# A change to a kernel

A Trainium2 kernel in Tile for eight cores. Each change is traced through the code before it is run; then its result is given, and at the end why.

## The inputs

From the reference program:

~~~python
D_MODEL = 1024
BATCH = 1
SEQ = 512
DEPTH = 1
MEM_LEN = 256
CHUNK = 128
A_GROUPS = 8
A_WIDTH = D_MODEL
A_GROUP_DIM = A_WIDTH // A_GROUPS
SB_HEADS = 8
SB_HEAD_DIM = D_MODEL // SB_HEADS
SB_WIDTH = SB_HEADS * SB_HEAD_DIM
Q_BLOCK = 128
MEM_HEADS = 4
MEM_HEAD_DIM = 128
MEM_WIDTH = MEM_HEADS * MEM_HEAD_DIM
N_EXPERTS = 64
TOP_K = 8
N_GROUPS = 8
TOPK_GROUPS = 4
EXPERT_HIDDEN = 256
SHARED_HIDDEN = 256
ROUTED_SCALE = 2.5
MOE_BLOCK = 256
LN_EPS = 1e-5
ALPHA = (2 * DEPTH) ** 0.25
BETA = (8 * DEPTH) ** -0.25
IN_WIDTH = 2 * A_WIDTH + 3 * SB_WIDTH + 2 * D_MODEL
kernel_name = "hybrid_gmlp_stickbreak_mem_moe_deepnorm"
~~~

The reference program's inputs, by name, type and shape, before any split over the cores:

~~~text
x: bfloat16 [1, 512, 1024]
mem: bfloat16 [1, 256, 1024]
ln_in_g: bfloat16 [1024]
ln_in_b: bfloat16 [1024]
w_in: bfloat16 [1, 1024, 7168]
b_in: bfloat16 [1, 7168]
ln_v_g: bfloat16 [1, 1024]
ln_v_b: bfloat16 [1, 1024]
w_spatial: bfloat16 [1, 8, 128, 128]
b_spatial: bfloat16 [1, 8, 128]
w_out: bfloat16 [1, 1024, 1024]
ln1_g: bfloat16 [1, 1024]
ln1_b: bfloat16 [1, 1024]
w_mem_q: bfloat16 [1, 1024, 512]
w_mem_kv: bfloat16 [1, 1024, 1024]
w_mem_o: bfloat16 [1, 512, 1024]
ln2_g: bfloat16 [1, 1024]
ln2_b: bfloat16 [1, 1024]
w_router: bfloat16 [1, 1024, 64]
router_bias: bfloat16 [1, 64]
w_exp_gate: bfloat16 [1, 64, 1024, 256]
w_exp_up: bfloat16 [1, 64, 1024, 256]
w_exp_down: bfloat16 [1, 64, 256, 1024]
w_sh_gate: bfloat16 [1, 1024, 256]
w_sh_up: bfloat16 [1, 1024, 256]
w_sh_down: bfloat16 [1, 256, 1024]
ln3_g: bfloat16 [1, 1024]
ln3_b: bfloat16 [1, 1024]
~~~

## The kernel

This version passes the check below.

~~~python
import contextlib
import concourse.bass as bass
from concourse import mybir
from concourse import masks
F32 = mybir.dt.float32
BF = mybir.dt.bfloat16
U32 = mybir.dt.uint32
I32 = mybir.dt.int32
AF = mybir.ActivationFunctionType
ALU = mybir.AluOpType
AX = mybir.AxisListType.X
CH = ("core_a", "core_b", "hbm")
GR = [list(range(8))]
ALPHA = 2.0 ** 0.25
EPS = 1e-5
BIG = 60000.0
INFLIGHT = 1280 * 1024
NW = 23
LNEXP = "natural_log_exp_and_others"
EXPTANH = "exp_and_others"
def input_shard_spec():
    return {
        "w_spatial": (None, CH, None, None),
        "b_spatial": (None, CH, None),
        "ln_v_g": (None, CH),
        "ln_v_b": (None, CH),
        "w_mem_kv": (None, None, CH),
        "w_exp_gate": (None, CH, None, None),
        "w_exp_up": (None, CH, None, None),
        "w_exp_down": (None, CH, None, None),
    }
def kernel(tc, ins, outs):
    nc = tc.nc
    with contextlib.ExitStack() as st:
        aps = {k: v[tuple(slice(None) for _ in v.shape)] for k, v in ins.items()}
        st.enter_context(tc.manual_schedule())
        _body(tc, nc, aps, outs[0], st)
def _body(tc, nc, ins, out, st):
    V, S, G, T = nc.vector, nc.scalar, nc.gpsimd, nc.tensor
    const = st.enter_context(tc.sbuf_pool(name="const", bufs=1))
    wts = st.enter_context(tc.sbuf_pool(name="wts", bufs=1))
    sb = st.enter_context(tc.sbuf_pool(name="sb", bufs=1))
    dram = st.enter_context(tc.tile_pool(name="dram", bufs=1, space=bass.MemoryType.DRAM))
    ps = st.enter_context(tc.psum_pool(name="ps", bufs=8))
    w4 = st.enter_context(tc.sbuf_pool(name="w4", bufs=NW))
    def psf(n=512):
        return ps.tile([128, n], F32, tag="ps", name="psf")
    def psb(n=1024):
        return ps.tile([128, n], BF, tag="ps", name="psb")
    def warm(n):
        p = psf()
        for _ in range(n):
            T.matmul(out=p[:].rearrange("p (a b) -> p a b", a=4), lhsT=ones[:], rhs=ones[:].unsqueeze(1).to_broadcast([128, 4, 128]), start=True, stop=True)
    def wtile(shape):
        return w4.tile(shape, BF, tag="w4", name="w4")
    X2d = dram.tile([640, 1024], BF, name="X2d")
    ACC = [dram.tile([640, 1024], BF, name="ACC%d" % i) for i in range(2)]
    allo = dram.tile([512, 1024], BF, name="allo")
    x = ins["x"][0]
    x_sb = sb.tile([128, 4, 1024], BF, tag="s8a", name="x_sb")
    for tt in range(4):
        nc.sync.dma_start(out=x_sb[:, tt, :], in_=x[tt * 128:(tt + 1) * 128, :])
    S.preload_act_table_set(LNEXP)
    ones = const.tile([128, 128], BF, name="ones")
    V.memset(ones[:], 1.0)
    neg1 = const.tile([128, 128], BF, name="neg1")
    V.memset(neg1[:], -1.0)
    ident = const.tile([128, 128], BF, name="ident")
    masks.make_identity(nc, ident[:])
    rows = const.tile([16, 128], BF, name="rows")
    for i, nm in enumerate(["ln_in_g", "ln_in_b"]):
        nc.gpsimd.dma_start(out=rows[8 * i:8 * i + 8, :], in_=ins[nm].rearrange("(k p) -> k p", p=128))
    rowsb = const.tile([8, 128], BF, name="rowsb")
    negL = const.tile([128, 128], BF, name="negL")
    G.affine_select(out=negL[:], in_=neg1[:], pattern=[[-1, 128]], compare_op=ALU.is_ge, fill=0.0, base=0, channel_multiplier=1)
    ust = const.tile([128, 128], BF, name="ust")
    G.affine_select(out=ust[:], in_=ones[:], pattern=[[1, 128]], compare_op=ALU.is_gt, fill=0.0, base=0, channel_multiplier=-1)
    ioti = const.tile([128, 128], I32, name="ioti")
    G.iota(ioti[:], pattern=[[1, 128]], base=0, channel_multiplier=0)
    pI = const.tile([128, 2], I32, name="pI")
    G.iota(pI[:, 0:1], pattern=[[0, 1]], base=0, channel_multiplier=1)
    halfr = const.tile([1, 128], BF, name="halfr")
    V.memset(halfr[:], 0.5)
    eps = const.tile([128, 1], F32, name="eps")
    V.memset(eps[:], EPS)
    pid = nc.partition_id()
    b_in7 = ins["b_in"][0].rearrange("(s n) -> s n", s=7)
    nc.gpsimd.dma_start(out=rowsb[0:7, :], in_=b_in7[:, bass.ds(pid * 128, 128)])
    nc.gpsimd.dma_start(out=rowsb[7:8, :], in_=ins["ln_v_g"])
    brow = const.tile([1, 2, 128], BF, name="brow")
    nc.gpsimd.dma_start(out=brow[:], in_=b_in7[1:5:3, bass.ds(pid * 128, 128)].unsqueeze(0))
    bsr = const.tile([1, 128], BF, name="bsr")
    nc.gpsimd.dma_start(out=bsr[:], in_=ins["b_spatial"][0])
    chain = []
    def big(out, in_):
        d = nc.sync.dma_start(out=out, in_=in_)
        size = 2
        for n in out.shape:
            size *= n
        total = size
        for prev, psize in reversed(chain):
            total += psize
            if total > INFLIGHT:
                tc.add_manual_dep(d.ins, prev.ins.name, mybir.DependencyInfo(mybir.DependencyClass.Sync, mybir.DependencyReason.DATA), reason="load order")
                break
        chain.append((d, size))
    xo = sb.tile([128, 512], BF, name="xo")
    memm = sb.tile([128, 4096], BF, tag="s8e", name="memm")
    mem_sb = memm[:, 0:2048].rearrange("p (m d) -> p m d", m=2)
    w_in = ins["w_in"][0]
    SEC = (1, 0, 3, 2, 4, 5, 6)
    win = [wtile([128, 8, 2, 128]) for _ in range(4)]
    def wsec(s, k):
        i = SEC.index(s)
        return win[i // 2][:, k, i % 2, :]
    big(out=mem_sb, in_=ins["mem"][0].rearrange("(m p) d -> p m d", p=128))
    for i, s_ in enumerate(SEC):
        nc.sync.dma_start(out=win[i // 2][:, :, i % 2, :], in_=w_in[:, bass.ds(pid * 128 + s_ * 1024, 128)].rearrange("(k p) n -> p k n", p=128))
    wsp = sb.tile([128, 128], BF, name="wsp")
    for h in range(2):
        nc.sync.dma_start(out=xo[h * 64:(h + 1) * 64, :], in_=x[bass.ds(pid * 64, 64), h * 512:(h + 1) * 512])
    nc.sync.dma_start(out=wsp[:], in_=ins["w_spatial"][0, 0])
    lvb = const.tile([128, 128], BF, name="lvb")
    nc.sync.dma_start(out=lvb[:], in_=ins["ln_v_b"][0].partition_broadcast(128))
    pairm = const.tile([128, 128], F32, name="pairm")
    for h in range(2):
        G.tensor_add(out=pairm[:, h * 64:(h + 1) * 64], in0=ident[:, 0:64], in1=ident[:, 64:128])
    G.tensor_scalar_mul(out=pairm[:], in0=pairm[:], scalar1=0.5)
    BCN = ["ln_in_g", "ln_in_b", "ln1_g", "ln1_b", "ln2_g", "ln2_b", "ln3_g", "ln3_b"]
    rows8 = const.tile([16, 512], BF, name="rows8")
    for v, nm in enumerate(BCN):
        src = ins[nm] if nm.startswith("ln_in") else ins[nm][0]
        nc.gpsimd.dma_start(out=rows8[2 * v:2 * v + 2, :], in_=src.rearrange("(h d) -> h d", h=2))
    pick8 = const.tile([16, 8, 2, 64], BF, name="pick8")
    G.memset(pick8[:], 1.0)
    G.affine_select(out=pick8[:], in_=pick8[:], pattern=[[-2, 8], [-1, 2], [0, 64]], compare_op=ALU.is_equal, fill=0.0, base=0, channel_multiplier=1)
    bc = {}
    def make_bc(nm, eng):
        v = BCN.index(nm)
        p = psf()
        T.matmul(out=p[:], lhsT=pick8[:, v, :, :].rearrange("r h t -> r (h t)"), rhs=rows8[:], start=True, stop=True)
        bc[nm] = const.tile([128, 512], BF, name="bc_" + nm)
        if eng is S:
            S.activation(out=bc[nm][:], in_=p[:], func=AF.Copy)
        else:
            V.tensor_copy(out=bc[nm][:], in_=p[:])
    wkv = wts.tile([128, 8, 128], BF, name="wkv")
    big(out=wkv[:], in_=ins["w_mem_kv"][0].rearrange("(k p) n -> p k n", p=128))
    wout, wmq, wmo = [], [], []
    for q in range(4):
        wout.append(wtile([128, 2, 1024]))
        big(out=wout[q][:], in_=ins["w_out"][0, q * 256:(q + 1) * 256, :].rearrange("(k p) n -> p k n", p=128))
    for q in range(2):
        wmq.append(wtile([128, 4, 512]))
        big(out=wmq[q][:], in_=ins["w_mem_q"][0, q * 512:(q + 1) * 512, :].rearrange("(k p) n -> p k n", p=128))
    for q in range(2):
        wmo.append(wtile([128, 2, 1024]))
        big(out=wmo[q][:], in_=ins["w_mem_o"][0, q * 256:(q + 1) * 256, :].rearrange("(k p) n -> p k n", p=128))
    wr = wts.tile([128, 8, 64], BF, name="wr")
    big(out=wr[:], in_=ins["w_router"][0].rearrange("(k p) n -> p k n", p=128))
    rbias = const.tile([64, 64], BF, name="rbias")
    big(out=rbias[:], in_=ins["router_bias"][0].partition_broadcast(64))
    zt = sb.tile([128, 1024], BF, tag="zt", name="zt")
    G.memset(zt[:], 0.0)
    big(out=X2d[512:640, :], in_=zt[:])
    wsg, wsu, wsd = wtile([128, 8, 256]), wtile([128, 8, 256]), wtile([128, 2, 1024])
    big(out=wsg[:], in_=ins["w_sh_gate"][0].rearrange("(k p) n -> p k n", p=128))
    big(out=wsu[:], in_=ins["w_sh_up"][0].rearrange("(k p) n -> p k n", p=128))
    big(out=wsd[:], in_=ins["w_sh_down"][0].rearrange("(k p) n -> p k n", p=128))
    def load_expert(e):
        g, u, d = wtile([128, 8, 256]), wtile([128, 8, 256]), wtile([128, 2, 1024])
        big(out=g[:], in_=ins["w_exp_gate"][0, e].rearrange("(k p) n -> p k n", p=128))
        big(out=u[:], in_=ins["w_exp_up"][0, e].rearrange("(k p) n -> p k n", p=128))
        big(out=d[:], in_=ins["w_exp_down"][0, e].rearrange("(k p) n -> p k n", p=128))
        return g, u, d
    def load_dyn(r):
        g, u, d = wtile([128, 8, 256]), wtile([128, 8, 256]), wtile([128, 2, 1024])
        big(out=g[:], in_=ins["w_exp_gate"][0][bass.ds(r, 1)].rearrange("o (k p) n -> p (o k) n", p=128))
        big(out=u[:], in_=ins["w_exp_up"][0][bass.ds(r, 1)].rearrange("o (k p) n -> p (o k) n", p=128))
        big(out=d[:], in_=ins["w_exp_down"][0][bass.ds(r, 1)].rearrange("o (k p) n -> p (o k) n", p=128))
        return g, u, d
    wexp = [load_expert(e) for e in range(3)]
    for i in range(10):
        big(out=ACC[i % 2][i // 2 * 128:(i // 2 + 1) * 128, :], in_=zt[:])
    wexp += [load_expert(e) for e in range(3, 8)]
    def rsqrt(rs, var):
        S.activation(out=rs, in_=var, func=AF.Ln, bias=eps[:rs.shape[0]])
        S.activation(out=rs, in_=rs, func=AF.Exp, scale=-0.5)
    xn = sb.tile([128, 4, 1024], BF, tag="s8b", name="xn")
    scr = sb.tile([128, 1024], BF, tag="f2a", name="scr")
    vac = sb.tile([128, 4, 4], F32, name="vac")
    def dve_stats(tt):
        stt = sb.tile([128, 2, 6], F32, tag="bnst", name="bnst", bufs=2)
        for h in range(2):
            V.bn_stats(out=stt[:, h, :], in_=x_sb[:, tt, h * 512:(h + 1) * 512])
        V.bn_aggr(out=vac[:, tt, 0:2], in_=stt[:])
    def norm(tt):
        V.tensor_scalar(out=xn[:, tt, :], in0=x_sb[:, tt, :], scalar1=vac[:, tt, 0:1], scalar2=vac[:, tt, 2:3], op0=ALU.subtract, op1=ALU.mult)
    pxt = [psb() for _ in range(4)]
    memT = memm[:, 2048:4096].rearrange("p (k m) -> p k m", k=8)
    mem_p = [psb() for _ in range(2)]
    def mem_t(k4):
        pt = mem_p[k4]
        for k in range(4):
            for m in range(2):
                T.transpose(out=pt[:, (k * 2 + m) * 128:(k * 2 + m + 1) * 128],
                            in_=mem_sb[:, m, (k4 * 4 + k) * 128:(k4 * 4 + k + 1) * 128], identity=ident[:])
    def mem_e(k4):
        pt = mem_p[k4]
        S.activation(out=memT[:, k4 * 4:k4 * 4 + 4, :].rearrange("p k m -> p (k m)"), in_=pt[:], func=AF.Copy)
    HPOS = {0: 0, 1: 1, 2: 2, 3: 3}
    xT = sb.tile([128, 8, 512], BF, tag="s8c", name="xT")
    def xev(hv):
        for k in (0, 4, 1, 5, 2, 6, 3, 7):
            src = pxt[hv * 2 + k // 4][:, (k % 4) * 256:(k % 4 + 1) * 256]
            dst = xT[:, k, hv * 256:(hv + 1) * 256]
            if k >= 4:
                S.activation(out=dst, in_=src, func=AF.Identity, bias=vec[:, 8 + k:9 + k], scale=vec[:, k:k + 1])
            else:
                V.tensor_scalar(out=dst, in0=src, scalar1=vec[:, k:k + 1], scalar2=vec[:, 8 + k:9 + k], op0=ALU.mult, op1=ALU.add)
    def xpt(tt):
        for k in range(8):
            c = (k % 4) * 256 + HPOS[tt] % 2 * 128
            T.transpose(out=pxt[HPOS[tt] // 2 * 2 + k // 4][:, c:c + 128], in_=xn[:, tt, k * 128:(k + 1) * 128], identity=ident[:])
    warm(12)
    vec = const.tile([128, 32], F32, name="vec")
    S.activation(out=scr[:], in_=x_sb[:, 1, :], func=AF.Copy, scale=1.0 / 1024, accum_out=vac[:, 1, 0:1])
    dve_stats(0)
    rsqrt(vac[:, 0, 2:3], vac[:, 0, 1:2])
    dve_stats(2)
    V.tensor_scalar_mul(out=vac[:, 1, 3:4], in0=vac[:, 1, 0:1], scalar1=-1.0 / 32)
    S.activation(out=scr[:], in_=x_sb[:, 1, :], func=AF.Square, scale=1.0 / 32, bias=vac[:, 1, 3:4], accum_out=vac[:, 1, 1:2])
    norm(0)
    rsqrt(vac[:, 1, 2:3], vac[:, 1, 1:2])
    rsqrt(vac[:, 2, 2:3], vac[:, 2, 1:2])
    xpt(0)
    dve_stats(3)
    rsqrt(vac[:, 3, 2:3], vac[:, 3, 1:2])
    pt = psb()
    T.transpose(out=pt[:, 0:16], in_=rows[:], identity=ident[0:16, 0:16])
    warm(2)
    mem_t(0)
    mem_t(1)
    norm(1)
    V.tensor_copy(out=vec[:, 0:16], in_=pt[:, 0:16])
    norm(2)
    norm(3)
    xpt(1)
    xpt(2)
    warm(2)
    xpt(3)
    xev(0)
    xev(1)
    warm(4)
    KORD = (0, 1, 2, 3, 4, 5, 6, 7)
    vb = sb.tile([128, 4, 128], BF, name="vb")
    va = sb.tile([128, 4, 128], F32, name="va")
    vst = sb.tile([128, 8], F32, name="vst")
    for tt in range(4):
        pv = psf()
        T.matmul(out=pv[:, 0:128], lhsT=ones[0:1, :], rhs=brow[:, 0, :], start=True, stop=False)
        for i, k in enumerate(KORD):
            T.matmul(out=pv[:, 0:128], lhsT=xT[:, k, tt * 128:(tt + 1) * 128], rhs=wsec(1, k), start=False, stop=(i == 7))
        S.activation(out=va[:, tt, :], in_=pv[:, 0:128], func=AF.Gelu)
        if 0 < tt < 3:
            mem_e(tt - 1)
        stt = sb.tile([128, 6], F32, tag="vst6", name="vst6", bufs=2)
        V.bn_stats(out=stt[:], in_=va[:, tt, :])
        V.bn_aggr(out=vst[:, 2 * tt:2 * tt + 2], in_=stt[:])
        V.scalar_tensor_tensor(out=vst[:, 2 * tt + 1:2 * tt + 2], in0=vst[:, 2 * tt:2 * tt + 1], scalar=vst[:, 2 * tt:2 * tt + 1],
                               in1=vst[:, 2 * tt + 1:2 * tt + 2], op0=ALU.mult, op1=ALU.add)
        if tt == 0:
            pt = psb()
            T.transpose(out=pt[:, 0:8], in_=rowsb[:], identity=ident[0:8, 0:8])
            V.tensor_copy(out=vec[:, 16:24], in_=pt[:, 0:8])
            hb = const.tile([128, 2], F32, name="hb")
            V.tensor_scalar_mul(out=hb[:], in0=vec[:, 21:23], scalar1=0.5)
    vsta = sb.tile([128, 8, 8], F32, name="vsta")
    kva = sb.tile([128, 8, 256], BF, tag="s8a", name="kva")
    mT = sb.tile([128, 8, 64], BF, name="mT")
    gl = sb.tile([128, 4, 8], F32, name="gl")
    xst = contextlib.ExitStack()
    cc = xst.enter_context(tc.collective(replica_groups=GR, shared_outs=[vsta[:], kva[:], mT[:], X2d[0:512, :], gl[:]], sems=5))
    r_v, r_kv, r_m, r_x, r_g = cc.sems
    cc.remote_dma_broadcast_einops(vsta[:], vst[:], remote_sem=r_v, repeat="R p f -> S p R f")
    cc.wait_inc(r_v, 16, acquire=[vsta[:]])
    def proj(s):
        p = psf()
        for i, k in enumerate(KORD):
            T.matmul(out=p[:], lhsT=wsec(s, k), rhs=xT[:, k, :], start=(i == 0), stop=(i == 7))
        return p
    iotf = const.tile([128, 128], BF, name="iotf")
    G.tensor_copy(out=iotf[:], in_=ioti[:])
    V.tensor_single_scalar(out=pI[:, 1:2], in_=pI[:, 0:1], scalar=15, op=ALU.bitwise_and)
    pF = const.tile([128, 2], F32, name="pF")
    G.tensor_copy(out=pF[:], in_=pI[:])
    phi = const.tile([128, 1], F32, name="phi")
    G.tensor_sub(out=phi[:], in0=pF[:, 0:1], in1=pF[:, 1:2])
    G.tensor_scalar_mul(out=phi[:], in0=phi[:], scalar1=4.0)
    dump = const.tile([128, 1], F32, name="dump")
    G.tensor_scalar_add(out=dump[:], in0=pF[:, 0:1], scalar1=512.0)
    ndump = const.tile([128, 1], F32, name="ndump")
    G.tensor_scalar_mul(out=ndump[:], in0=dump[:], scalar1=-1.0)
    tok2 = const.tile([128, 4, 2], F32, name="tok2")
    for a in range(4):
        G.tensor_copy(out=tok2[:, a, 0:1], in_=phi[:])
        G.tensor_scalar_add(out=tok2[:, a, 1:2], in0=pF[:, 1:2], scalar1=16.0 * a)
    r5 = sb.tile([128, 4, 8, 5], BF, name="r5")
    G.tensor_copy(out=r5[:, :, :, 0:2], in_=tok2[:].unsqueeze(2).to_broadcast([128, 4, 8, 2]))
    G.memset(r5[:, :, :, 4], 1.0)
    r5e = sb.tile([128, 2, 4, 5], BF, name="r5e")
    G.tensor_copy(out=r5e[:, :, :, 0:2], in_=tok2[:].unsqueeze(1).to_broadcast([128, 2, 4, 2]))
    G.memset(r5e[:, :, :, 4], 1.0)
    sl = sb.tile([128, 40], BF, name="sl")
    G.memset(sl[:, 32:40], 0.0)
    def own_stats(src):
        bs = sb.tile([128, 6], F32, tag="obs", name="obs", bufs=2)
        V.bn_stats(out=bs[:], in_=src)
        mv = sb.tile([128, 2], F32, tag="omv", name="omv", bufs=3)
        V.bn_aggr(out=mv[:], in_=bs[:])
        return mv
    def ln_own(src, big_op=None, mv=None):
        mv = mv or own_stats(src)
        pc = psf()
        T.matmul(out=pc[:, 0:2], lhsT=pairm[:], rhs=mv[:], start=True, stop=True)
        ms = sb.tile([128, 4], F32, tag="oms", name="oms", bufs=4)
        V.tensor_copy(out=ms[:, 0:2], in_=pc[:, 0:2])
        V.tensor_sub(out=ms[:, 2:3], in0=mv[:, 0:1], in1=pc[:, 0:1])
        if big_op is not None:
            big_op(ms[:, 0:1])
        V.scalar_tensor_tensor(out=ms[:, 1:2], in0=ms[:, 2:3], scalar=ms[:, 2:3], in1=ms[:, 1:2], op0=ALU.mult, op1=ALU.add)
        rsqrt(ms[:, 3:4], ms[:, 1:2])
        return ms[:, 0:1], ms[:, 3:4]
    pu = proj(0)
    gu = sb.tile([128, 512], F32, tag="f2a", name="gu")
    S.activation(out=gu[:], in_=pu[:], func=AF.Gelu, bias=vec[:, 16:17])
    S.preload_act_table_set(LNEXP)
    mvo = own_stats(xo[:])
    kT = sb.tile([128, 512], BF, name="kT")
    qT = sb.tile([128, 512], BF, name="qT")
    p = proj(3)
    V.tensor_scalar_add(out=kT[:], in0=p[:], scalar1=vec[:, 19:20])
    trin = const.tile([128, 128], BF, name="trin")
    V.tensor_scalar(out=trin[:], in0=ust[:], scalar1=1e30, scalar2=-1e30, op0=ALU.mult, op1=ALU.add)
    til = const.tile([128, 128], BF, name="til")
    V.tensor_scalar_mul(out=til[:], in0=negL[:], scalar1=-0.5)
    wsm = sb.tile([128, 128], BF, name="wsm")
    V.tensor_mul(out=wsm[:], in0=wsp[:], in1=til[:])
    p = proj(2)
    V.tensor_scalar(out=qT[:], in0=p[:], scalar1=vec[:, 18:19], scalar2=128.0 ** -0.5, op0=ALU.add, op1=ALU.mult)
    pt = psb()
    T.transpose(out=pt[:, 0:128], in_=wsm[:], identity=ident[:])
    wsT = sb.tile([128, 128], BF, name="wsT")
    V.tensor_copy(out=wsT[:], in_=pt[:, 0:128])
    NKB = [512 - 128 * kb for kb in range(4)]
    zs, exs, sps, ats = [], [], [], []
    spat = sb.tile([128, 8, 512], BF, tag="s8d", name="spat")
    for kb in range(4):
        n = NKB[kb]
        z = psf()
        T.matmul(out=z[:, 0:n], lhsT=kT[:, kb * 128:(kb + 1) * 128], rhs=qT[:, kb * 128:512], start=True, stop=True)
        zs.append(z)
    pvb = psf()
    for tt in range(4):
        c = slice(tt * 128, (tt + 1) * 128)
        T.matmul(out=pvb[:, c], lhsT=ones[0:1, :], rhs=brow[:, 1, :], start=True, stop=False)
        for i, k in enumerate(KORD):
            T.matmul(out=pvb[:, c], lhsT=xT[:, k, c], rhs=wsec(4, k), start=False, stop=(i == 7))
    pB = psf()
    T.matmul(out=pB[:, 0:128], lhsT=lvb[:], rhs=wsT[:], start=True, stop=False)
    T.matmul(out=pB[:, 0:128], lhsT=halfr[:], rhs=bsr[:], start=False, stop=True)
    B2 = sb.tile([128, 128], F32, name="B2")
    pga = proj(5)
    for kb in range(4):
        n = NKB[kb]
        ex = sb.tile([128, n], F32, tag="ex%d" % kb, name="ex")
        V.tensor_scalar_min(out=ex[:], in0=zs[kb][:, 0:n], scalar1=30.0)
        exs.append(ex)
    pgb = proj(6)
    vsum = sb.tile([128, 8], F32, name="vsum")
    V.tensor_reduce(out=vsum[:], in_=vsta[:].rearrange("p r c -> p c r"), axis=AX, op=ALU.add)
    vm = sb.tile([128, 4, 2], F32, name="vm")
    V.tensor_scalar_mul(out=vm[:].rearrange("p a b -> p (a b)"), in0=vsum[:], scalar1=0.125)
    vv = sb.tile([128, 4], F32, name="vv")
    V.tensor_mul(out=vv[:], in0=vm[:, :, 0], in1=vm[:, :, 0])
    V.tensor_sub(out=vv[:], in0=vm[:, :, 1], in1=vv[:])
    V.tensor_scalar_max(out=vv[:], in0=vv[:], scalar1=0.0)
    vr = sb.tile([128, 4], F32, name="vr")
    for kb in range(4):
        m = NKB[kb]
        S.activation(out=exs[kb][:], in_=exs[kb][:], func=AF.Exp)
        S.activation(out=exs[kb][:], in_=exs[kb][:], func=AF.Ln, bias=1.0)
        sp = spat[:, kb, :]
        V.tensor_tensor(out=sp[:, 0:m], in0=exs[kb][:], in1=zs[kb][:, 0:m], op=ALU.max)
        V.tensor_mul(out=sp[:, 0:128], in0=sp[:, 0:128], in1=ust[:])
        sps.append(sp)
        if kb == 1:
            rsqrt(vr[:], vv[:])
            vh = sb.tile([128, 4, 128], BF, name="vh")
            for tt in range(4):
                G.tensor_scalar(out=vh[:, tt, :], in0=va[:, tt, :], scalar1=vm[:, tt, 0:1], scalar2=vr[:, tt:tt + 1], op0=ALU.subtract, op1=ALU.mult)
    V.tensor_copy(out=B2[:], in_=pB[:, 0:128])
    S.preload_act_table_set(EXPTANH)
    ta = sb.tile([128, 512], F32, tag="f2b", name="ta")
    S.activation(out=ta[:], in_=pga[:], func=AF.Tanh, bias=hb[:, 0:1], scale=0.5)
    tb = sb.tile([128, 512], F32, tag="r2", name="tb")
    def lw(kb):
        n = NKB[kb]
        l = psf()
        T.matmul(out=l[:, 0:n], lhsT=kT[:, kb * 128:(kb + 1) * 128], rhs=qT[:, kb * 128:512], start=True, stop=False)
        T.matmul(out=l[:, 0:128], lhsT=ident[:], rhs=trin[:], start=False, stop=False)
        T.matmul(out=l[:, 0:n], lhsT=negL[:], rhs=sps[kb][:, 0:n], start=False, stop=(kb == 3))
        for kb2 in range(kb + 1, 4):
            o = (kb2 - kb) * 128
            T.matmul(out=l[:, o:n], lhsT=neg1[:], rhs=sps[kb2][:, 0:n - o], start=False, stop=(kb2 == 3))
        at = spat[:, 4 + kb, :]
        S.activation(out=at[:, 0:n], in_=l[:, 0:n], func=AF.Exp)
        ats.append(at)
    pm = psf()
    for tt in range(4):
        T.matmul(out=pm[:, tt * 128:(tt + 1) * 128], lhsT=vh[:, tt, :], rhs=wsT[:], start=True, stop=True)
    m2 = sb.tile([128, 512], F32, tag="m2", name="m2")
    V.scalar_tensor_tensor(out=m2[:].rearrange("p (a b) -> p a b", a=4), in0=pm[:].rearrange("p (a b) -> p a b", a=4), scalar=vec[:, 23:24],
                           in1=B2[:].unsqueeze(1).to_broadcast([128, 4, 128]), op0=ALU.mult, op1=ALU.add)
    V.tensor_mul(out=m2[:], in0=m2[:], in1=gu[:])
    V.tensor_scalar_mul(out=vb[:].rearrange("p a b -> p (a b)"), in0=pvb[:], scalar1=0.5)
    V.scalar_tensor_tensor(out=m2[:], in0=ta[:], scalar=1.0, in1=m2[:], op0=ALU.add, op1=ALU.mult)
    for kb in (0, 1, 2, 3):
        lw(kb)
        if kb == 1:
            S.activation(out=tb[:], in_=pgb[:], func=AF.Tanh, bias=hb[:, 1:2], scale=0.5)
    S.preload_act_table_set(LNEXP)
    m3 = sb.tile([128, 512], F32, tag="ex0", name="m3")
    mg = sb.tile([128, 512], BF, name="mg")
    for hv in range(2):
        py = psf()
        for kb in range(2 * hv + 2):
            o = max(kb * 128, hv * 256)
            T.matmul(out=py[:, o:hv * 256 + 256], lhsT=vb[:, kb, :], rhs=ats[kb][:, o - kb * 128:hv * 256 + 256 - kb * 128], start=(kb == 0), stop=(kb == 2 * hv + 1))
        c = slice(hv * 256, hv * 256 + 256)
        V.scalar_tensor_tensor(out=m3[:, c], in0=tb[:, c], scalar=1.0, in1=py[:, c], op0=ALU.add, op1=ALU.mult)
        V.tensor_add(out=mg[:, c], in0=m2[:, c], in1=m3[:, c])
    cc.remote_dma_broadcast_einops(mT[:], mg[:], remote_sem=r_m, rearrange="R c (S t) -> S c R t")
    kvs = sb.tile([128, 512], BF, name="kvs")
    pk = psf()
    for k in range(8):
        T.matmul(out=pk[:, 0:256], lhsT=wkv[:, k, :], rhs=memT[:, k, :], start=(k == 0), stop=(k == 7))
    pv = psf()
    for m in range(2):
        for k in range(8):
            T.matmul(out=pv[:, m * 128:(m + 1) * 128], lhsT=memT[:, k, m * 128:(m + 1) * 128], rhs=wkv[:, k, :], start=(k == 0), stop=(k == 7))
    V.tensor_copy(out=kvs[:, 0:256], in_=pk[:, 0:256])
    V.tensor_copy(out=kvs[:, 256:512], in_=pv[:, 0:256])
    pay = sb.tile([128, 256], BF, name="pay")
    V.tensor_copy(out=pay[:], in_=kvs[:, bass.ds((pid // 4) * 256, 256)])
    cc.remote_dma_broadcast_einops(kva[:], pay[:], remote_sem=r_kv, repeat="R p f -> S p R f")
    cc.wait_inc(r_m, 16, acquire=[mT[:]])
    cc.wait_inc(r_kv, 16, acquire=[kva[:]])
    mean, rs = ln_own(xo[:], mv=mvo)
    make_bc("ln_in_g", S)
    make_bc("ln_in_b", S)
    warm(4)
    xr = sb.tile([128, 512], F32, tag="b2", name="xr")
    V.scalar_tensor_tensor(out=xr[:], in0=xo[:], scalar=mean, in1=bc["ln_in_g"][:], op0=ALU.subtract, op1=ALU.mult)
    V.scalar_tensor_tensor(out=xr[:], in0=xr[:], scalar=rs, in1=bc["ln_in_b"][:], op0=ALU.mult, op1=ALU.add)
    make_bc("ln1_g", S)
    make_bc("ln1_b", S)
    make_bc("ln2_g", S)
    make_bc("ln2_b", S)
    make_bc("ln3_g", S)
    make_bc("ln3_b", S)
    warm(8)
    def own_T(src, name):
        dst = sb.tile([128, 4, 2, 64], BF, name=name)
        pt = psb()
        for kk in range(4):
            T.transpose(out=pt[:, kk * 128:(kk + 1) * 128], in_=src[:, kk * 128:(kk + 1) * 128], identity=ident[:])
        V.tensor_copy(out=dst[:].rearrange("p k h t -> p (k h t)"), in_=pt[:, 0:512])
        return dst
    HK = [(h, kk) for h in range(2) for kk in range(4)]
    p = psf()
    for k in range(8):
        for h in range(2):
            T.matmul(out=p[h * 64:(h + 1) * 64, :], lhsT=mT[:, k, :], rhs=wout[k // 2][:, k % 2, h * 512:(h + 1) * 512], start=(k == 0), stop=(k == 7))
    r1 = sb.tile([128, 512], F32, tag="r2", name="r1")
    V.scalar_tensor_tensor(out=r1[:], in0=xr[:], scalar=ALPHA, in1=p[:], op0=ALU.mult, op1=ALU.add)
    mean, rs = ln_own(r1[:], lambda mean: V.scalar_tensor_tensor(out=r1[:], in0=r1[:], scalar=mean, in1=bc["ln1_g"][:], op0=ALU.subtract, op1=ALU.mult))
    x1b = sb.tile([128, 512], BF, tag="h1", name="x1b", bufs=2)
    V.scalar_tensor_tensor(out=x1b[:], in0=r1[:], scalar=rs, in1=bc["ln1_b"][:], op0=ALU.mult, op1=ALU.add)
    x1T = own_T(x1b, "x1T")
    b1 = sb.tile([128, 512], F32, tag="b2", name="b1")
    V.scalar_tensor_tensor(out=b1[:], in0=r1[:], scalar=rs, in1=bc["ln1_b"][:], op0=ALU.mult, op1=ALU.add)
    pq = psf()
    for h in range(4):
        for k, (hf, kk) in enumerate(HK):
            T.matmul(out=pq[:, h * 64:(h + 1) * 64], lhsT=wmq[k // 4][:, k % 4, h * 128:(h + 1) * 128], rhs=x1T[:, kk, hf, :], start=(k == 0), stop=(k == 7))
    qm = sb.tile([128, 256], BF, name="qm")
    S.activation(out=qm[:], in_=pq[:, 0:256], func=AF.Copy, scale=128.0 ** -0.5)
    pl = psf()
    for g in range(2):
        for b in range(2):
            hh = 2 * g + b
            T.matmul(out=pl[b * 64:(b + 1) * 64, g * 256:(g + 1) * 256], lhsT=qm[:, hh * 64:(hh + 1) * 64], rhs=kva[:, hh, 0:256], start=True, stop=True)
    P = sb.tile([128, 2, 256], BF, tag="h1", name="P", bufs=2)
    mx = sb.tile([128, 2], F32, name="mx")
    sm = sb.tile([128, 2], F32, name="sm")
    V.tensor_reduce(out=mx[:], in_=pl[:].rearrange("p (h m) -> p h m", h=2), axis=AX, op=ALU.max, negate=True)
    for g in range(2):
        S.activation(out=P[:, g, :], in_=pl[:, g * 256:(g + 1) * 256], func=AF.Exp, bias=mx[:, g:g + 1], accum_out=sm[:, g:g + 1])
    rsm = sb.tile([128, 2], F32, name="rsm")
    V.reciprocal(out=rsm[:], in_=sm[:])
    for g in range(2):
        V.tensor_scalar_mul(out=P[:, g, :], in0=P[:, g, :], scalar1=rsm[:, g:g + 1])
    pt = psb()
    for g in range(2):
        for m in range(2):
            T.transpose(out=pt[:, (g * 2 + m) * 128:(g * 2 + m + 1) * 128], in_=P[:, g, m * 128:(m + 1) * 128], identity=ident[:])
    PT = sb.tile([128, 4, 2, 64], BF, name="PT")
    V.tensor_copy(out=PT[:].rearrange("p a b t -> p (a b t)"), in_=pt[:, 0:512])
    po = psf()
    for h in range(4):
        for m in range(2):
            T.matmul(out=po[:, h * 64:(h + 1) * 64], lhsT=kva[:, 4 + h, m * 128:(m + 1) * 128],
                     rhs=PT[:, (h // 2) * 2 + m, h % 2, :], start=(m == 0), stop=(m == 1))
    oT = sb.tile([128, 256], BF, name="oT")
    V.tensor_copy(out=oT[:], in_=po[:, 0:256])
    p = psf()
    for k in range(4):
        for h in range(2):
            T.matmul(out=p[h * 64:(h + 1) * 64, :], lhsT=oT[:, k * 64:(k + 1) * 64], rhs=wmo[k // 2][:, k % 2, h * 512:(h + 1) * 512], start=(k == 0), stop=(k == 3))
    r2 = sb.tile([128, 512], F32, tag="r2", name="r2")
    V.scalar_tensor_tensor(out=r2[:], in0=b1[:], scalar=ALPHA, in1=p[:], op0=ALU.mult, op1=ALU.add)
    mean, rs = ln_own(r2[:], lambda mean: V.scalar_tensor_tensor(out=r2[:], in0=r2[:], scalar=mean, in1=bc["ln2_g"][:], op0=ALU.subtract, op1=ALU.mult))
    x2b = sb.tile([128, 512], BF, tag="h1", name="x2b", bufs=2)
    V.scalar_tensor_tensor(out=x2b[:], in0=r2[:], scalar=rs, in1=bc["ln2_b"][:], op0=ALU.mult, op1=ALU.add)
    ix = cc.remote_dma_broadcast_einops(X2d[0:512, :], x2b[:], remote_sem=r_x, repeat="R (h t) d -> S (R t) (h d)", sizes={"h": 2})
    x2T = own_T(x2b, "x2T")
    pr = psf()
    for k, (hf, kk) in enumerate(HK):
        T.matmul(out=pr[0:64, 0:64], lhsT=x2T[:, kk, hf, :], rhs=wr[:, k, :], start=(k == 0), stop=(k == 7))
    sc = sb.tile([64, 64], F32, name="sc")
    S.activation(out=sc[:], in_=pr[0:64, 0:64], func=AF.Exp, scale=-1.0)
    V.tensor_scalar_add(out=sc[:], in0=sc[:], scalar1=1.0)
    V.reciprocal(out=sc[:], in_=sc[:])
    sel = sb.tile([64, 8, 8], F32, name="sel")
    V.tensor_add(out=sel[:].rearrange("p a b -> p (a b)"), in0=sc[:], in1=rbias[:])
    g8 = sb.tile([64, 8, 8], F32, name="g8")
    for g in range(8):
        V.max(out=g8[:, g, :], in_=sel[:, g, :])
    gs = sb.tile([64, 8], F32, name="gs")
    V.tensor_add(out=gs[:], in0=g8[:, :, 0], in1=g8[:, :, 1])
    gt = sb.tile([64, 8], F32, name="gt")
    V.max(out=gt[:], in_=gs[:])
    gm = sb.tile([64, 8], F32, name="gm")
    V.tensor_scalar(out=gm[:], in0=gs[:], scalar1=gt[:, 3:4], scalar2=-BIG, op0=ALU.is_lt, op1=ALU.mult)
    ss = sb.tile([64, 8, 8], F32, name="ss")
    V.tensor_tensor(out=ss[:], in0=sel[:], in1=gm[:].unsqueeze(2).to_broadcast([64, 8, 8]), op=ALU.add)
    e8 = sb.tile([64, 8], F32, name="e8")
    V.max(out=e8[:], in_=ss[:].rearrange("p a b -> p (a b)"))
    gw = sb.tile([64, 64], F32, name="gw")
    gsum = sb.tile([64, 1], F32, name="gsum")
    V.scalar_tensor_tensor(out=gw[:], in0=ss[:].rearrange("p a b -> p (a b)"), scalar=e8[:, 7:8], in1=sc[:], op0=ALU.is_ge, op1=ALU.mult, accum_out=gsum[:])
    grc = sb.tile([64, 1], F32, name="grc")
    V.reciprocal(out=grc[:], in_=gsum[:])
    V.tensor_scalar(out=gw[:], in0=gw[:], scalar1=grc[:], scalar2=2.5, op0=ALU.mult, op1=ALU.mult)
    ig = cc.remote_dma_broadcast_einops(gl[:], gw[:], remote_sem=r_g, rearrange="R (a b) (S e) -> S (R b) a e", sizes={"a": 4, "S": 8})
    cc.wait_inc(r_g, ig, acquire=[gl[:]])
    cc.wait_inc(r_x, ix, acquire=[X2d[0:512, :]])
    xst.close()
    def gateup(xs, n, wg, wu):
        pg = psf()
        for j, w in ((0, wg), (1, wg), (2, wu), (3, wu)):
            hc = j % 2
            for k in range(8):
                T.matmul(out=pg[:, j * n:(j + 1) * n], lhsT=w[:, k, hc * 128:(hc + 1) * 128], rhs=xs(k), start=(k == 0), stop=(k == 7))
        return pg
    def act_mul(pg, n):
        sg = sb.tile([128, 256], F32, tag="sg", name="sg", bufs=2)
        S.activation(out=sg[:, 0:2 * n], in_=pg[:, 0:2 * n], func=AF.Silu)
        hT = sb.tile([128, 2, 128], BF, tag="hT", name="hT", bufs=2)
        V.tensor_mul(out=hT[:, :, 0:n], in0=sg[:, 0:2 * n].rearrange("p (c n) -> p c n", c=2), in1=pg[:, 2 * n:4 * n].rearrange("p (c n) -> p c n", c=2))
        return hT
    pg_sh = gateup(lambda k: x2T[:, k % 4, k // 4, :], 64, wsg, wsu)
    b3 = sb.tile([128, 512], F32, tag="b2", name="b3")
    V.scalar_tensor_tensor(out=b3[:], in0=r2[:], scalar=rs, in1=bc["ln2_b"][:], op0=ALU.mult, op1=ALU.add)
    hT_sh = act_mul(pg_sh, 64)
    p_sh = psf()
    for c in range(2):
        for h in range(2):
            T.matmul(out=p_sh[h * 64:(h + 1) * 64, :], lhsT=hT_sh[:, c, 0:64], rhs=wsd[:, c, h * 512:(h + 1) * 512], start=(c == 0), stop=(c == 1))
    V.scalar_tensor_tensor(out=b3[:], in0=b3[:], scalar=ALPHA, in1=p_sh[:], op0=ALU.mult, op1=ALU.add)
    redo = sb.tile([128, 8, 512], BF, tag="s8d", name="redo")
    rede = sb.tile([128, 8, 512], BF, tag="s8f", name="rede")
    o8 = sb.tile([128, 8, 512], BF, tag="s8e", name="o8")
    cc = xst.enter_context(tc.collective(replica_groups=GR, shared_outs=[redo[:], rede[:], o8[:]], sems=5))
    r_ao, *r_ae, r_o0, r_o1 = cc.sems
    V.tensor_single_scalar(out=sl[:, 0:32], in_=gl[:].rearrange("p a e -> p (a e)"), scalar=0.0, op=ALU.is_gt)
    pp = psf()
    T.matmul(out=pp[:, 0:40], lhsT=ust[:], rhs=sl[:], start=True, stop=False)
    for i in range(1, 5):
        T.matmul(out=pp[:, 8 * i:40], lhsT=ones[:], rhs=sl[:, 0:40 - 8 * i], start=False, stop=(i == 4))
    mb = sb.tile([128, 32], F32, name="mb")
    V.tensor_scalar(out=mb[:], in0=sl[:, 0:32], scalar1=-BIG, scalar2=BIG, op0=ALU.mult, op1=ALU.add)
    V.tensor_copy(out=r5[:, :, :, 2], in_=gl[:])
    V.tensor_tensor(out=r5[:, :, :, 3], in0=gl[:], in1=r5[:, :, :, 2], op=ALU.subtract)
    pos = sb.tile([128, 4, 8], F32, name="pos")
    V.tensor_add(out=pos[:].rearrange("p a e -> p (a e)"), in0=mb[:], in1=pp[:, 0:32])
    def onehot(poscol, off, n):
        Sa = sb.tile([128, 128], BF, tag="Sa", name="Sa", bufs=12)
        if off == 0:
            V.tensor_scalar(out=Sa[:, 0:n], in0=iotf[:, 0:n], scalar1=poscol, scalar2=None, op0=ALU.is_equal)
        else:
            V.tensor_scalar(out=Sa[:, 0:n], in0=iotf[:, 0:n], scalar1=float(off), scalar2=poscol, op0=ALU.add, op1=ALU.is_equal)
        return Sa
    def hots(blocks):
        return [[onehot(pc(a), off, n) for a in range(4)] for pc, rc, off, n in blocks]
    def slots(blocks, hot=None):
        m = len(blocks)
        hot = hot or hots(blocks)
        pi = psf()
        for i, (pc, rc, off, n) in enumerate(blocks):
            for a in range(4):
                T.matmul(out=pi[0:n, 5 * i:5 * i + 5], lhsT=hot[i][a][:, 0:n], rhs=rc(a), start=(a == 0), stop=(a == 3))
        p5 = pi[0:n, 0:5 * m].rearrange("p (m c) -> p m c", c=5)
        q = sb.tile([128, 8, 5], F32, tag="q", name="q", bufs=6)
        V.tensor_copy(out=q[0:n, 0:m, :], in_=p5)
        t = sb.tile([128, 2, 8], F32, tag="qt", name="qt", bufs=6)
        V.tensor_scalar(out=t[0:n, 0, 0:m], in0=q[0:n, 0:m, 4], scalar1=ndump[0:n], scalar2=dump[0:n], op0=ALU.mult, op1=ALU.add)
        V.tensor_add(out=t[0:n, 1, 0:m], in0=q[0:n, 0:m, 0], in1=q[0:n, 0:m, 1])
        idx = sb.tile([128, 8], U32, tag="idx", name="idx", bufs=6)
        V.tensor_add(out=idx[0:n, 0:m], in0=t[0:n, 0, 0:m], in1=t[0:n, 1, 0:m])
        gt_ = sb.tile([128, 8], F32, tag="gtt", name="gtt", bufs=6)
        V.tensor_add(out=gt_[0:n, 0:m], in0=q[0:n, 0:m, 2], in1=q[0:n, 0:m, 3])
        return [(idx[0:n, i:i + 1], gt_[0:n, i:i + 1]) for i in range(m)]
    xga = sb.tile([128, 4, 1024], BF, tag="s8a", name="xga")
    xgb = sb.tile([128, 4, 1024], BF, tag="s8b", name="xgb")
    xgc = sb.tile([128, 4, 1024], BF, tag="s8c", name="xgc")
    xgs = [xga[:, i, :] for i in range(4)] + [xgb[:, i, :] for i in range(4)] + [xgc[:, 0, :]]
    def gather(b, idx, n=128):
        G.indirect_dma_start(out=xgs[b][0:n], out_offset=None, in_=X2d[:, :], in_offset=bass.IndirectOffsetOnAxis(ap=idx, axis=0))
    def xpose(b, src, n=128):
        xgT = xgc[:, 1 + b % 3, :].rearrange("p (k n) -> p k n", k=8)
        for hv in range(2):
            pt = psb()
            p3 = pt[:, 0:512].rearrange("p (k n) -> p k n", k=4)
            for k in range(4):
                T.transpose(out=p3[:, k, 0:n], in_=xgs[src][0:n, (hv * 4 + k) * 128:(hv * 4 + k + 1) * 128], identity=ident[0:n, 0:n])
            if hv == 0:
                V.tensor_copy(out=xgT[:, 0:4, 0:n], in_=p3[:, :, 0:n])
            else:
                S.activation(out=xgT[:, 4:8, 0:n], in_=p3[:, :, 0:n], func=AF.Copy)
        return xgT
    def down(b, hT, wd, idx, gate, n=128, odd=0):
        y = xgs[b % 9]
        for h in range(2):
            p = psf()
            for c in range(2):
                T.matmul(out=p[0:n, :], lhsT=hT[:, c, 0:n], rhs=wd[:, c, h * 512:(h + 1) * 512], start=(c == 0), stop=(c == 1))
            if h == 0:
                S.activation(out=y[0:n, 0:512], in_=p[0:n, :], func=AF.Copy, scale=gate)
            else:
                V.tensor_scalar_mul(out=y[0:n, 512:1024], in0=p[0:n, :], scalar1=gate)
        G.indirect_dma_start(out=ACC[odd][:, :], out_offset=bass.IndirectOffsetOnAxis(ap=idx, axis=0), in_=y[0:n, :], in_offset=None, compute_op=ALU.add)
    def blk(e):
        return (lambda a, e=e: pos[:, a, e:e + 1], lambda a, e=e: r5[:, a, e, :], 0, 128)
    ids = slots([blk(0)])
    gather(0, ids[0][0])
    warm(5)
    ids += slots([blk(1), blk(2)])
    gather(1, ids[1][0])
    gather(2, ids[2][0])
    warm(5)
    ids += slots([blk(3), blk(4)])
    for e in range(3, 5):
        gather(e, ids[e][0])
    xts, hts = {}, {}
    NB = [128] * 8 + [64]
    def gu(b):
        n = NB[b]
        pg = gateup(lambda k, t=xts[b]: t[:, k, 0:n], n, wexp[b][0], wexp[b][1])
        hts[b] = act_mul(pg, n)
    warm(2)
    xts[0] = xpose(0, 0)
    gu(0)
    xts[1] = xpose(1, 1)
    cnt = sb.tile([128, 8], F32, name="cnt")
    V.tensor_copy(out=cnt[:], in_=pp[:, 32:40])
    c8 = sb.tile([128, 8], F32, name="c8")
    V.max(out=c8[:], in_=cnt[:])
    i8 = sb.tile([128, 8], U32, name="i8")
    V.max_index(out=i8[:], in_max=c8[:], in_values=cnt[:])
    ex0 = nc.values_load(i8[0:1, 0:1], engines=[mybir.EngineType.SP], min_val=0, max_val=7)
    wexp.append(load_dyn(ex0))
    i8f = sb.tile([128, 8], F32, name="i8f")
    V.tensor_copy(out=i8f[:], in_=i8[:])
    eh = sb.tile([128, 2, 8], F32, name="eh")
    pe = sb.tile([128, 2, 4], F32, name="pe")
    tmp48 = sb.tile([128, 4, 8], F32, name="tmp48")
    ge = sb.tile([128, 2, 4], F32, name="ge")
    def pick(i):
        V.tensor_scalar(out=eh[:, i, :], in0=iotf[:, 0:8], scalar1=i8f[:, i:i + 1], scalar2=None, op0=ALU.is_equal)
        eb = eh[:, i, :].unsqueeze(1).to_broadcast([128, 4, 8])
        V.tensor_mul(out=tmp48[:], in0=pos[:], in1=eb)
        V.tensor_reduce(out=pe[:, i, :], in_=tmp48[:], axis=AX, op=ALU.add)
        V.tensor_mul(out=tmp48[:], in0=gl[:], in1=eb)
        V.tensor_reduce(out=ge[:, i, :], in_=tmp48[:], axis=AX, op=ALU.add)
        V.tensor_copy(out=r5e[:, i, :, 2], in_=ge[:, i, :])
        V.tensor_tensor(out=r5e[:, i, :, 3], in0=ge[:, i, :], in1=r5e[:, i, :, 2], op=ALU.subtract)
    def blk2(i, off, n):
        return (lambda a: pe[:, i, a:a + 1], lambda a: r5e[:, i, a, :], off, n)
    gu(1)
    for n in range(9):
        if n == 3:
            pick(0)
        if n < 4:
            late = [blk(5 + n) if n < 3 else blk2(0, 128, 64)]
            hot = hots(late)
        if n + 2 < 9:
            xts[n + 2] = xpose(n + 2, n + 2, NB[n + 2])
        if n == 0:
            down(n, hts[n], wexp[n][2], *ids[n], NB[n], n % 2)
        elif n == 7:
            down(n, hts[n], wexp[n][2], *ids[n], NB[n], n % 2)
            gu(n + 1)
        else:
            if n + 1 < 9:
                gu(n + 1)
            down(n, hts[n], wexp[n][2], *ids[n], NB[n], n % 2)
        if n < 4:
            ids += slots(late, hot)
            gather(n + 5, ids[n + 5][0], NB[n + 5])
        if n == 4:
            cc2 = sb.tile([128, 2], F32, name="cc2")
            c1m = sb.tile([128, 2], F32, name="c1m")
            V.tensor_scalar_add(out=c1m[:, 0:1], in0=c8[:, 0:1], scalar1=-64.0)
            V.tensor_scalar_add(out=c1m[:, 1:2], in0=c8[:, 0:1], scalar1=-128.0)
            V.tensor_tensor(out=cc2[:], in0=c8[:, 1:3], in1=c1m[:], op=ALU.max)
            cci = sb.tile([128, 2], I32, name="cci")
            V.tensor_copy(out=cci[:], in_=cc2[:])
            pick(1)
    c2v = nc.values_load(cci[0:1, 0:1], min_val=-200, max_val=512)
    c3v = nc.values_load(cci[0:1, 1:2], min_val=-200, max_val=512)
    ex1 = nc.values_load(i8[0:1, 1:2], engines=[mybir.EngineType.SP], min_val=0, max_val=7)
    def one(b, bl, w):
        n = bl[3]
        (ig_,) = slots([bl])
        gather(b % 8, ig_[0], n)
        xt = xpose(b, b % 8, n)
        pg = gateup(lambda k: xt[:, k, 0:n], n, w[0], w[1])
        down(b, act_mul(pg, n), w[2], *ig_, n)
    ob = sb.tile([128, 2, 256], BF, tag="h1", name="ob", bufs=2)
    clr = G.memset(ob[:], 0.0)
    ia = cc.remote_dma_broadcast_einops(redo[:], ACC[1][0:512, :], remote_sem=r_ao, rearrange="R (S t) (h d) -> S (h t) R d", sizes={"h": 2})
    tc.add_manual_dep(cc.last_trigger.ins, clr.ins.name, mybir.DependencyInfo(mybir.DependencyClass.Sync, mybir.DependencyReason.DATA), reason="store first")
    with tc.If(c2v > 128):
        one(0, blk2(0, 192, 64), load_dyn(ex0))
        one(1, blk2(1, 128, 128), load_dyn(ex1))
        with tc.If(c3v > 128):
            V.tensor_add(out=eh[:, 0, :], in0=eh[:, 0, :], in1=eh[:, 1, :])
            V.tensor_scalar(out=tmp48[:], in0=pos[:], scalar1=256.0, scalar2=BIG, op0=ALU.is_lt, op1=ALU.mult)
            V.tensor_mul(out=tmp48[:], in0=tmp48[:], in1=eh[:, 0, :].unsqueeze(1).to_broadcast([128, 4, 8]))
            V.tensor_add(out=pos[:], in0=pos[:], in1=tmp48[:])
            n = 2
            for e in range(8):
                w = load_dyn(e)
                for j in range(1, 4):
                    one(n, (lambda a, e=e: pos[:, a, e:e + 1], lambda a, e=e: r5[:, a, e, :], 128 * j, 128), w)
                    n += 1
    av = ACC[0][0:512, :].rearrange("t (h j d) -> t j h d", h=2, j=2)
    redv = rede[:].rearrange("p r (j d) -> p r j d", j=2)
    ihs = []
    for j in range(2):
        ihs.append(cc.remote_dma_broadcast_einops(redv[:, :, j, :], av[:, j], remote_sem=r_ae[j], rearrange="R (S t) h d -> S (h t) R d"))
    S.preload_act_table_set(LNEXP)
    cc.wait_inc(r_ao, ia, acquire=[redo[:]])
    warm(5)
    pj = [psf(), psf()]
    for j in range(2):
        for r in range(8):
            T.matmul(out=pj[j][:, 0:256], lhsT=ident[:], rhs=redo[:, r, j * 256:(j + 1) * 256], start=(r == 0), stop=False)
    st3 = sb.tile([128, 2, 6], F32, name="st3")
    for j in range(2):
        cc.wait_inc(r_ae[j], ihs[j], acquire=[redv[:, :, j, :]])
        for r in range(8):
            T.matmul(out=pj[j][:, 0:256], lhsT=ident[:], rhs=redv[:, r, j, :], start=False, stop=(r == 7))
        bj = b3[:, j * 256:(j + 1) * 256]
        V.tensor_add(out=bj, in0=bj, in1=pj[j][:, 0:256])
        V.bn_stats(out=st3[:, j, :], in_=bj)
    mv3 = sb.tile([128, 2], F32, name="mv3")
    V.bn_aggr(out=mv3[:], in_=st3[:])
    mean, rs = ln_own(b3[:], lambda mean: V.scalar_tensor_tensor(out=b3[:], in0=b3[:], scalar=mean, in1=bc["ln3_g"][:], op0=ALU.subtract, op1=ALU.mult), mv3)
    o8v = o8[:].rearrange("p r (j d) -> p r j d", j=2)
    incs = []
    for j, r_o in enumerate((r_o0, r_o1)):
        V.scalar_tensor_tensor(out=ob[:, j, :], in0=b3[:, j * 256:(j + 1) * 256], scalar=rs, in1=bc["ln3_b"][:, j * 256:(j + 1) * 256], op0=ALU.mult, op1=ALU.add)
        incs.append(cc.remote_dma_broadcast_einops(o8v[:, :, j, :], ob[:, j, :], remote_sem=r_o, repeat="R p d -> S p R d"))
    for j, r_o in enumerate((r_o0, r_o1)):
        cc.wait_inc(r_o, incs[j], acquire=[o8v[:, :, j, :]])
        for h in range(2):
            (nc.sync if h == 0 else nc.scalar).dma_start(
                out=out[0].rearrange("(r t) d -> t r d", t=64)[:, :, h * 512 + j * 256:h * 512 + (j + 1) * 256],
                in_=o8v[h * 64:(h + 1) * 64, :, j, :])
    xst.close()
~~~

## The check

Each version is built for the chip and then run in the instruction-level simulator with its race detector on. The run must end, and the outputs must be finite and agree with the reference within bounds. A version can fail by a data race, a semaphore race, a deadlock, NaN or inf, wrong values, a read of memory that it has not written, or a refusal by the build. The simulator fills memory that was never written with NaN and refuses most reads of bytes that still belong to an earlier tile. Tile gives a tile its slot at its first write; tiles of one tag take their slots in the order in which the code first writes them, while other ready work may be reordered; a deadlock over slots is found when the kernel is built.

## Change 1, to the kernel above

~~~diff
--- before.py
+++ after.py
@@ -2,6 +2,8 @@
 import concourse.bass as bass
 from concourse import mybir
 from concourse import masks
+from concourse.libnrt import PhysicalAddress, logical_to_physical_core_id
+from concourse.replica_groups import get_dma_mask_from_physical
 F32 = mybir.dt.float32
 BF = mybir.dt.bfloat16
 U32 = mybir.dt.uint32
@@ -454,6 +456,8 @@
     pay = sb.tile([128, 256], BF, name="pay")
     V.tensor_copy(out=pay[:], in_=kvs[:, bass.ds((pid // 4) * 256, 256)])
     cc.remote_dma_broadcast_einops(kva[:], pay[:], remote_sem=r_kv, repeat="R p f -> S p R f")
+    o8 = sb.tile([128, 8, 512], BF, tag="s8e", name="o8")
+    G.memset(o8[:, 1:8, :], 0.0)
     cc.wait_inc(r_m, 16, acquire=[mT[:]])
     cc.wait_inc(r_kv, 16, acquire=[kva[:]])
     mean, rs = ln_own(xo[:], mv=mvo)
@@ -591,7 +595,6 @@
     V.scalar_tensor_tensor(out=b3[:], in0=b3[:], scalar=ALPHA, in1=p_sh[:], op0=ALU.mult, op1=ALU.add)
     redo = sb.tile([128, 8, 512], BF, tag="s8d", name="redo")
     rede = sb.tile([128, 8, 512], BF, tag="s8f", name="rede")
-    o8 = sb.tile([128, 8, 512], BF, tag="s8e", name="o8")
     cc = xst.enter_context(tc.collective(replica_groups=GR, shared_outs=[redo[:], rede[:], o8[:]], sems=5))
     r_ao, *r_ae, r_o0, r_o1 = cc.sems
     V.tensor_single_scalar(out=sl[:, 0:32], in_=gl[:].rearrange("p a e -> p (a e)"), scalar=0.0, op=ALU.is_gt)
@@ -790,12 +793,19 @@
     V.bn_aggr(out=mv3[:], in_=st3[:])
     mean, rs = ln_own(b3[:], lambda mean: V.scalar_tensor_tensor(out=b3[:], in0=b3[:], scalar=mean, in1=bc["ln3_g"][:], op0=ALU.subtract, op1=ALU.mult), mv3)
     o8v = o8[:].rearrange("p r (j d) -> p r j d", j=2)
-    incs = []
-    for j, r_o in enumerate((r_o0, r_o1)):
-        V.scalar_tensor_tensor(out=ob[:, j, :], in0=b3[:, j * 256:(j + 1) * 256], scalar=rs, in1=bc["ln3_b"][:, j * 256:(j + 1) * 256], op0=ALU.mult, op1=ALU.add)
-        incs.append(cc.remote_dma_broadcast_einops(o8v[:, :, j, :], ob[:, j, :], remote_sem=r_o, repeat="R p d -> S p R d"))
-    for j, r_o in enumerate((r_o0, r_o1)):
-        cc.wait_inc(r_o, incs[j], acquire=[o8v[:, :, j, :]])
+    for j in range(2):
+        V.scalar_tensor_tensor(out=o8v[:, 0, j, :], in0=b3[:, j * 256:(j + 1) * 256], scalar=rs, in1=bc["ln3_b"][:, j * 256:(j + 1) * 256], op0=ALU.mult, op1=ALU.add)
+    for arm in tc.SwitchCoreId([mybir.EngineType.Pool], n=128):
+        rank = arm.logical % 8
+        phys = [logical_to_physical_core_id(arm.logical - rank + r, arm.node_id_4) for r in range(8)]
+        to = PhysicalAddress.from_phys(phys[0], node_id=arm.node_id_4)
+        for j, r_o in enumerate((r_o0, r_o1)):
+            if rank:
+                cc.remote_dma(o8v[:, rank, j, :], o8v[:, 0, j, :], remote_sem=r_o, pid=to.pnc, routing_id=to.rid,
+                              dma_engine_mask=get_dma_mask_from_physical(phys[rank], phys[0]))
+            else:
+                cc.wait_inc(r_o, sum(get_dma_mask_from_physical(p, phys[0]).bit_count() for p in phys[1:]), acquire=[o8v[:, 1:8, j, :]])
+    for j in range(2):
         for h in range(2):
             (nc.sync if h == 0 else nc.scalar).dma_start(
                 out=out[0].rearrange("(r t) d -> t r d", t=64)[:, :, h * 512 + j * 256:h * 512 + (j + 1) * 256],
~~~

### Trace

1. Hunks in order.
 - Imports: `PhysicalAddress`, `logical_to_physical_core_id`, `get_dma_mask_from_physical`. No memory is touched.
 - After the `kva` broadcast: `o8` (tag "s8e", [128, 8, 512] BF, 8192 bytes per partition) is declared earlier, and `G.memset(o8[:, 1:8, :], 0.0)` is added.
 - Before the second collective: the old `o8` declaration goes. `shared_outs` still names `o8`.
 - Tail: two broadcasts of `ob` and two waits on every core go. Added are two Vector writes into `o8v[:, 0, j, :]`, a Pool-only switch over 128 core ids, a `remote_dma` per half on ranks 1 to 7, and a `wait_inc` per half on rank 0. The stores to `out` stay outside the switch.

2. Slot "s8e". Its earlier tile is `memm`, [128, 4096] BF, also 8192 bytes, so the pool does not grow. The last readers of `memm` are the `pk` and `pv` matmuls on `memT`. These are written before the memset, and Tile makes the release depend on all accessors. Can the memset wait in a cycle? It waits for the TensorE reads. The `kva` trigger stands ahead of it in the code, and `pay` needs those same matmuls. `pk` and `pv` need `wkv` and `memT`, neither of which needs Pool work after the memset. No cycle follows.

3. The memset operand. Pool writes SBUF, blocks 1 to 7, 7 × 512 = 3584 elements per partition, in BF. GpSimd may write SBUF; PSUM is the memory it cannot reach. Block 0 is left unwritten here. Its first reader is either the remote send or the local store, and both come after the Vector writes for j = 0 and j = 1, which together cover columns 0:256 and 256:512. No unwritten byte is read.

4. Can a peer's data land in rank 0's blocks before rank 0's memset has finished, and then be overwritten by zeros? The memset precedes `tc.collective(... shared_outs=[redo[:], rede[:], o8[:]] ...)` in the code, with `o8` named there. Tile tracks accesses to the tile, and the peers' sends come after the `redo` and `rede` exchanges of this collective, which need contributions from every core. Thousands of instructions also separate the two, though elapsed time is no ordering. How the ready signal is built is not printed; the naming of `o8` at the opening is the visible tie.

5. Vector writes in the tail. Inputs are `b3` in fp32, the [128, 1] scalar `rs`, and `bc["ln3_b"]`; the output is BF in SBUF. The shape is [128, 256] on both sides. This is the previous operation with another destination. A local write into a shared output without `acquire` is new. Block 0 is never a remote destination, because destinations use `rank` in 1 to 7, so the bytes are disjoint. Whether the builder accepts it is not visible.

6. The switch, run by hand. For logical 0, rank = 0, so both `wait_inc` calls run, each with the sum of seven mask bit counts. For logical 1, rank = 1: two sends go to `phys[0]`, into block 1 columns 0:256 and 256:512. For logical 4, the block is 4. For logical 7, it is block 7. Arms 8 to 127 repeat this by group of eight.
 Source and destination each have 128 × 256 elements. For rank r the mask is `get_dma_mask_from_physical(phys[r], phys[0])`, the same call that rank 0 sums over `phys[1:]`, so the expected number follows the same masks. The Trainium skill says, for an ordinary HWDGE DMA, that participating engines each post one increment and the sequencer adds the rest to 16; for this remote call under a mask it does not say. The count is consistent as written.

7. Do the two halves share a semaphore? j = 0 uses `r_o0` and j = 1 uses `r_o1`. Neither wait can be met by the other half. On ranks 1 to 7 nothing increments these semaphores, and nothing waits on them, so no wait there hangs.

8. Ordering of the stores on rank 0. They run on SP and ACT, while the waits sit in a Pool arm. The link is `acquire=[o8v[:, 1:8, j, :]]`, a tracked access to the bytes the stores read. Block 0 is tied by its Vector write. The removed waits covered blocks 0 to 7 from all cores; on rank 0 the replacement covers 1 to 7 remotely and 0 locally. Rank 0 therefore stores all eight blocks correctly: block r holds rank r's 64 tokens in two partition halves.

9. The same stores on ranks 1 to 7. Earlier, `repeat="R p d -> S p R d"` delivered every sender's block to every receiver, so each core stored the whole result. Now every `remote_dma` has one target: `to = PhysicalAddress.from_phys(phys[0], ...)`. What fills `o8` on rank 3?
 - Block 0 gets rank 3's own tokens, from the Vector write.
 - Blocks 1 to 7 get zeros, from the memset, with no sender at all.
 The stores are not conditional and use `(r t)` with r as the block index. Rank 3 writes its own tokens 192 to 255 at rows 0 to 63, and zeros at rows 64 to 511. The values are finite, never-written memory is not involved, and 448 of 512 rows are zero.

10. Is `out` one buffer that rank 0 could repair? All eight cores previously stored the full result with no order among cores, so a shared buffer would have been written eight times concurrently. The printed code instead reads as a full copy per core. If one shared buffer did exist, zeros from seven cores would now compete with rank 0's rows, which is no better. Only a comparison confined to rank 0's copy leaves the result right; the lines that choose which cores are compared are left out.

11. Weighing. Slot reuse, first writes, semaphore counts and the rank 0 stores close on their lines. Acceptance of the arm-local waits and of the local write into a shared output stays open but shows no fault. What is certain on every schedule is that seven cores end with zeros in rows 64 to 511 and misplaced rows in 0 to 63. The forecast is finite but wrong output on ranks 1 to 7, with a pass remaining likely enough if only rank 0's copy is compared.

Verdict before the run: it gives wrong values (chance of passing: 45 in 100).

### Result

The version passed the check.

## Why change 1 passed

A near version read memory that it had not written, or went out of bounds:

~~~text
concourse.bass_interp.WorkerFailure: Worker process crashed during simulation: 2 (exit code 1), 3 (exit code 1), 4 (exit code 1), 5 (exit code 1), 6 (exit code 1), 7 (exit code 1), 8 (exit code 1)
Worker 2 raised RuntimeError: Attempt to read data for sbuf tensor o8_1063 (id: 172) accessed memory that's potentially conflicting with
- memm_162 (line 110, id: 21)
(The other workers' errors are in this exception's `raised`, and on stderr.)
~~~

From that version to this one:

~~~diff
--- before.py
+++ after.py
@@ -457,4 +457,6 @@
     V.tensor_copy(out=pay[:], in_=kvs[:, bass.ds((pid // 4) * 256, 256)])
     cc.remote_dma_broadcast_einops(kva[:], pay[:], remote_sem=r_kv, repeat="R p f -> S p R f")
+    o8 = sb.tile([128, 8, 512], BF, tag="s8e", name="o8")
+    G.memset(o8[:, 1:8, :], 0.0)
     cc.wait_inc(r_m, 16, acquire=[mT[:]])
     cc.wait_inc(r_kv, 16, acquire=[kva[:]])
@@ -594,5 +596,4 @@
     redo = sb.tile([128, 8, 512], BF, tag="s8d", name="redo")
     rede = sb.tile([128, 8, 512], BF, tag="s8f", name="rede")
-    o8 = sb.tile([128, 8, 512], BF, tag="s8e", name="o8")
     cc = xst.enter_context(tc.collective(replica_groups=GR, shared_outs=[redo[:], rede[:], o8[:]], sems=5))
     r_ao, *r_ae, r_o0, r_o1 = cc.sems
~~~

The change could most easily have broken in the stores on ranks 1 to 7. They still read all of `o8v[h * 64:(h + 1) * 64, :, j, :]`, but every `remote_dma` now targets `phys[0]`, so no peer fills blocks 1 to 7 there. `G.memset(o8[:, 1:8, :], 0.0)` gives those blocks defined bytes that belong to `o8`, and the two Vector writes give block 0.

The near version lacks only the memset and the early declaration. Workers 2 to 8 crashed and worker 1 is not listed, which fits rank 0 being the one whose blocks arrive. Worker 2's message names `o8_1063` conflicting with `memm_162`: both tiles carry tag "s8e", and the unfilled blocks still held `memm`. The message names no instruction, but the stores are the only reads of blocks 1 to 7 on those cores; the sends read block 0, which the Vector writes fill. The rule, that most reads of bytes that still belong to an earlier tile are refused, comes from the check, and the message shows it for these reads.

On rank 0, `wait_inc(..., acquire=[o8v[:, 1:8, j, :]])` executes nothing itself; it makes the later stores wait for the count, and after the join for the largest announced over the arms.

Rows 64 to 511 on ranks 1 to 7 are zeros, yet the run passed. So the zeros there were not held against it, which likely means the result is taken from rank 0.

On a chip. No chip run of this version is shown, and a pass in the simulator leaves that open.

The trace in hindsight. Step 10 stands: it said that "Only a comparison confined to rank 0's copy leaves the result right". Step 11 and the verdict went wrong, by giving that case less than even odds. The code pointed there: the switch delivers to `phys[0]` alone, and `G.memset(o8[:, 1:8, :], 0.0)` has no use on rank 0, where peers overwrite those blocks; its purpose is to let the other cores' stores read legal bytes. Step 9's facts stand, but its values do not decide the verdict.

Step 7 says nothing on ranks 1 to 7 waits on these semaphores. The join pads their arms up to the largest count over the arms, so a store after the join is under that announcement too; no hang resulted.

Step 4 was right that elapsed time is no ordering and that the visible tie is the memset preceding the opening of a collective naming `o8[:]`; the `redo` and `rede` exchanges it also cites do not read the memset's bytes. Step 2's slot reasoning is sound, though it never asked what bytes would lie there without the memset.

To carry over. When a broadcast becomes a send to one core while the stores stay unconditional, check what the other cores' stores read: each byte needs a write under that tile's own name, and which core's output counts decides whether filler is harmless.
